# A change to a kernel

A Trainium2 kernel in Tile. Each change is traced through the code before it is run; then its result is given, and at the end why.

## The inputs

From the reference program:

~~~python
D_MODEL = 2048
BATCH = 1
SEQ = 256
DEPTH = 2
D_CONV = D_MODEL // 2
CONV_WIDTH = 31
D_POOL = D_MODEL // 2
POOL_WINDOWS = (2, 4, 8, 16)
POOL_GROUP = D_POOL // len(POOL_WINDOWS)
D_SHORT = D_MODEL
SHORT_WIDTH = 3
D_FF = -(-8 * D_MODEL // (3 * 256)) * 256
N_EVEN = (DEPTH + 1) // 2
N_ODD = DEPTH // 2
EPS = 1e-6
kernel_name = 'hybrid_conformer_pool_shortconv_block'
_drawn_inputs = setup_inputs
def setup_inputs(seed: int = 0) -> dict:
    key = jax.random.key(seed)
    ks = jax.random.split(key, 20)
    d = D_MODEL
    x = jax.random.normal(ks[0], (BATCH, SEQ, d), jnp.float32)
    mix_norm_e = 1.0 + 0.02 * jax.random.normal(ks[1], (N_EVEN, d), jnp.float32)
    w_in_e = _normal(ks[2], (N_EVEN, d, 2 * D_CONV + D_POOL), d)
    conv_w_e = _normal(ks[3], (N_EVEN, CONV_WIDTH, D_CONV), CONV_WIDTH)
    conv_b_e = 0.02 * jax.random.normal(ks[4], (N_EVEN, D_CONV), jnp.float32)
    ln_g_e = 1.0 + 0.02 * jax.random.normal(ks[5], (N_EVEN, D_CONV), jnp.float32)
    ln_b_e = 0.02 * jax.random.normal(ks[6], (N_EVEN, D_CONV), jnp.float32)
    w_pool_e = _normal(ks[7], (N_EVEN, len(POOL_WINDOWS), POOL_GROUP, POOL_GROUP), POOL_GROUP)
    pool_scale_e = 1.0 + 0.02 * jax.random.normal(ks[8], (N_EVEN, D_POOL), jnp.float32)
    w_out_e = _normal(ks[9], (N_EVEN, D_CONV + D_POOL, d), D_CONV + D_POOL)
    mix_norm_o = 1.0 + 0.02 * jax.random.normal(ks[10], (N_ODD, d), jnp.float32)
    w_in_o = _normal(ks[11], (N_ODD, d, 3 * D_SHORT), d)
    conv_w_o = _normal(ks[12], (N_ODD, SHORT_WIDTH, D_SHORT), SHORT_WIDTH)
    w_out_o = _normal(ks[13], (N_ODD, D_SHORT, d), D_SHORT)
    ffn_norm = 1.0 + 0.02 * jax.random.normal(ks[14], (DEPTH, d), jnp.float32)
    w_gate = _normal(ks[15], (DEPTH, d, D_FF), d)
    w_up = _normal(ks[16], (DEPTH, d, D_FF), d)
    w_down = _normal(ks[17], (DEPTH, D_FF, d), D_FF)
    final_norm = 1.0 + 0.02 * jax.random.normal(ks[18], (d,), jnp.float32)
    return {'x': x, 'mix_norm_e': mix_norm_e, 'w_in_e': w_in_e, 'conv_w_e': conv_w_e,
            'conv_b_e': conv_b_e, 'ln_g_e': ln_g_e, 'ln_b_e': ln_b_e, 'w_pool_e': w_pool_e,
            'pool_scale_e': pool_scale_e, 'w_out_e': w_out_e, 'mix_norm_o': mix_norm_o,
            'w_in_o': w_in_o, 'conv_w_o': conv_w_o, 'w_out_o': w_out_o, 'ffn_norm': ffn_norm,
            'w_gate': w_gate, 'w_up': w_up, 'w_down': w_down, 'final_norm': final_norm}
def setup_inputs(seed=0):
    import zlib
    import numpy as np
    out = dict(_drawn_inputs(seed))
    spreads = {}
    factors = {'mix_norm_e': 2.921,
     'ln_g_e': 19.951,
     'ln_b_e': 21.259,
     'pool_scale_e': 4.055,
     'mix_norm_o': 2.696,
     'ffn_norm': 2.831,
     'final_norm': 8.082,
     'conv_b_e': 4.981}
    for name, (base, spread) in spreads.items():
        noise = np.random.default_rng([zlib.crc32(name.encode()), seed]).standard_normal(out[name].shape)
        drawn = base * np.exp(spread * noise) if base else spread * noise
        out[name] = __import__('jax').numpy.asarray(drawn.astype(out[name].dtype))
    for name, factor in factors.items():
        out[name] = (out[name] * factor).astype(out[name].dtype)
    return out
~~~

## The kernel

This version passes the check below.

~~~python
from collections import deque
from contextlib import ExitStack, nullcontext
from functools import partial
import numpy as np
import concourse.bass as bass
import concourse.tile as tile
from concourse import mybir
from concourse._compat import with_exitstack
F32 = mybir.dt.float32
F32R = mybir.dt.float32r
AF = mybir.ActivationFunctionType
ALU = mybir.AluOpType
PSUM = bass.MemoryType.PSUM
P = 128
T = 256
D = 2048
NC = D // P
DC = 1024
NA = DC // P
FF = 5632
NF = FF // P
NH = NF // 2
CW = 31
SW = 3
EPS = 1e-6
WINDOWS = (2, 4, 8, 16)
M0_ORDER = (
    ("pool", 3), ("conv", 2), ("conv", 3), ("pool", 2), ("conv", 4), ("conv", 5), ("pool", 1),
    ("pool", 0), ("conv", 6), ("conv", 7),
)
POOL_ORDER = [i for kind, i in M0_ORDER if kind == "pool"]
POOL_CHUNKS = [2 * g + j for g in POOL_ORDER for j in range(2)]
VECS = {}
_at = 0
for _name, _n in (
    ("mix_norm_e", NC), ("mix_norm_o", NC), ("ffn_norm0", NC), ("ffn_norm1", NC),
    ("final_norm", NC), ("conv_b", NA), ("ln_g", NA), ("ln_b", NA), ("pool_scale", NA),
    ("conv_w_e", NA * CW), ("conv_w_o", NC * SW), ("identity", P),
):
    VECS[_name] = _at
    _at += _n
NVEC = _at
SECTIONS = ((1, 7), (2, 2), (2, 4), (2, 3), (2, 3), (2, 3))
SIZES = [2 * g + p for g, p in SECTIONS]
FIRST = [sum(SIZES[:i]) for i in range(len(SIZES))]
SLOT_A = max(SIZES[0::2])
SLOTS = SLOT_A + max(SIZES[1::2])
LEAD = (96,) + (0,) * len(SECTIONS)
FORMS_AT, REST_AT = 28, 70
TAIL = (0,) * (len(SECTIONS) - 1) + (30, 0)
FORMS = ("M1", "M2", "M3", "M7", "M5", "M6", "M4")
SUB_OF = {"M1": (0, 0), "M3": (1, 0), "M2": (1, 512), "M5": (2, 0), "M7": (2, 512), "M6": (3, 0), "M4": (3, 512)}
SUB_FIRST = (0, 2, 6, 10)
STEPS = 14
RUN = 14
GROUP_STEPS = 4 * STEPS
def section_order(i):
    g, p = SECTIONS[i]
    return list(range(2 * g, 2 * g + p)) + list(range(2 * g))
def window_counts(w):
    blocks = 0
    if w < len(SECTIONS):
        blocks += SECTIONS[w][1] * 2 * NC
    if w:
        blocks += SIZES[w - 1] * NC
    steps = SECTIONS[w][0] * GROUP_STEPS if w < len(SECTIONS) else 0
    return blocks, steps
def merged(w):
    blocks, steps = window_counts(w)
    inner = blocks - LEAD[w] - TAIL[w]
    kinds = [0] * LEAD[w]
    done = 0
    for b in range(inner + 1):
        upto = steps if b == inner else steps * b // inner // RUN * RUN
        kinds += [1] * (upto - done)
        done = upto
        if b < inner:
            kinds.append(0)
    return kinds + [0] * TAIL[w]
WINDOW_KINDS = [merged(w) for w in range(len(SECTIONS) + 1)]
M0_BLOCKS = 24 * NC + 16 + NC * NC
M1_BLOCKS = 48 * NC + NC * NC
KINDS = [0] * M0_BLOCKS
for _w in WINDOW_KINDS:
    KINDS += _w
KINDS += [0] * M1_BLOCKS
for _w in WINDOW_KINDS:
    KINDS += _w
P_AT = [t for t, kind in enumerate(KINDS) if not kind]
S_AT = [t for t, kind in enumerate(KINDS) if kind]
N_P = len(P_AT)
X_CHUNKS = [1] + [2] * 7 + [1]
def x_of(u):
    return X_CHUNKS[u] if u < len(X_CHUNKS) else 0
def p_units():
    sizes = [4 * n for n in X_CHUNKS]
    while sum(sizes) < N_P:
        sizes.append(min(16, N_P - sum(sizes)))
    at = 0
    for n in sizes:
        yield P_AT[at], "P", at, n
        at += n
PIECE = 8
UNITS = sorted([*p_units(), *((S_AT[i], "S", i // STEPS, 16) for i in range(0, len(S_AT), STEPS))])
UNITS = [(t, kind, at, n + 2 * x_of(u)) for u, (t, kind, at, n) in enumerate(UNITS)]
UNIT_AT = [sum(u[3] for u in UNITS[:i]) for i in range(len(UNITS))]
N_BLOCKS = sum(u[3] for u in UNITS)
def all_pieces():
    for u, (t, kind, at, n) in enumerate(UNITS):
        if kind == "P":
            x = 2 * x_of(u)
            for o in range(0, n - x, PIECE):
                yield P_AT[at + o], u, ("P", at + o), (x + o, min(PIECE, n - x - o))
        else:
            for sub, first in enumerate(SUB_FIRST):
                yield S_AT[at * STEPS + first], u, ("S", at, sub), sub
PIECES = sorted(all_pieces(), key=lambda x: x[0])
REST_AT0 = 3
LOOK = 3
LOOK_M0 = 4
AHEAD = 2
WARM = 12
KEEP = 8
XS_AT = 112
Y_AT = 16
CAT_AT = 80
SF_AT = 68
S_SHIFT = 12
W_ROOM = PIECE * P + 64
SPARE_AT = 56
SPARE = range(0, M0_BLOCKS - 64)
POOL_SPLIT = range(72, 24 * NC + 16 + 7 * NC + 8)
PRODUCTS = range(2, CW, 2)
PACE = {"dve": 3.2, "ln": 3.0, "wait": 1.0, "now": 0.0, "form": 6.0}
@with_exitstack
def block_kernel(ctx: ExitStack, tc: tile.TileContext, xT: bass.AP, xtok: bass.AP, vec: bass.AP, wall: bass.AP, out: bass.AP):
    nc = tc.nc
    const = ctx.enter_context(tc.tile_pool(name="const", bufs=1))
    act = ctx.enter_context(tc.tile_pool(name="act", bufs=1))
    wst = ctx.enter_context(tc.tile_pool(name="wst", bufs=4))
    whl = ctx.enter_context(tc.tile_pool(name="whl", bufs=5))
    tmp = ctx.enter_context(tc.tile_pool(name="tmp", bufs=2))
    ps_st = ctx.enter_context(tc.tile_pool(name="ps_st", bufs=1, space=PSUM))
    banks = {}
    loaded, ready = {}, {}
    cursor = {"token": 0, "piece": 0, "P": 0, "S": 0}
    relief = []
    def new_acc(shape=(P, T), name="acc"):
        return banks["acc"].tile(list(shape), F32, name=name, tag="acc")
    def fetch(u):
        if u < len(UNITS) and u not in loaded:
            n, off = UNITS[u][3], UNIT_AT[u] * P * P
            loaded[u] = w = wst.tile([P, 16 * P], F32, name="w")
            state_pe["dma"] = nc.sync.dma_start(w[:, : n * P], wall[off : off + n * P * P].rearrange("(p f) -> p f", p=P)).ins
    def halves_of(src, at, n, engine, spare=False):
        if spare:
            hi, lo = (banks["spare"].tile([P, W_ROOM], F32R, name=x)[:, SPARE_AT : SPARE_AT + n] for x in ("hi", "lo"))
        else:
            hi, lo = (whl.tile([P, W_ROOM], F32R, name=x)[:, at : at + n] for x in ("hi", "lo"))
        nc.scalar.copy(hi, src)
        engine.tensor_tensor(out=lo, in0=src, in1=hi, op=ALU.subtract)
        return hi, lo
    def prepare(i):
        if i >= len(PIECES):
            return
        _, u, key, what = PIECES[i]
        if key in ready:
            return
        fetch(u)
        w = loaded[u]
        if key[0] == "P":
            o, n = what
            for j in range(x_of(u)):
                norm.scale(sum(X_CHUNKS[:u]) + j, w[:, j * T : (j + 1) * T])
            engine = nc.vector
            if key[1] in POOL_SPLIT:
                if relief:
                    relief.pop()
                else:
                    engine = nc.gpsimd
            ready[key] = halves_of(w[:, o * P : (o + n) * P], 0, n * P, engine, key[1] in SPARE and i % 6 == 5)
            return
        lo, n = ((0, 512), (1024, 1024), (0, 1024), (1024, 1024))[what]
        ready[key] = halves_of(w[:, lo : lo + n], S_SHIFT, n, nc.vector)
        if what == 0:
            nc.vector.tensor_tensor(out=w[:, :1024], in0=w[:, 512:1536], in1=w[:, :1024], op=ALU.subtract)
        if what == 1:
            nc.vector.tensor_tensor(out=w[:, 1024:1536], in0=w[:, 1024:1536], in1=w[:, :512], op=ALU.subtract)
            nc.vector.tensor_tensor(out=w[:, 1536:], in0=w[:, 1024:1536], in1=w[:, 1536:], op=ALU.subtract)
    def advance():
        t, i = cursor["token"], cursor["piece"]
        while i < len(PIECES) and PIECES[i][0] <= t:
            i += 1
        look = LOOK_M0 if t < M0_BLOCKS else LOOK
        for j in range(cursor["piece"], i + look):
            prepare(j)
        if i + look <= len(PIECES):
            for u in range(PIECES[i + look - 1][1] + 1, PIECES[i + look - 1][1] + AHEAD):
                fetch(u)
        cursor["token"], cursor["piece"] = t + 1, i
    def next_block():
        assert KINDS[cursor["token"]] == 0
        advance()
        b = cursor["P"]
        cursor["P"] = b + 1
        at = max(k[1] for k in ready if k[0] == "P" and k[1] <= b)
        hi, lo = ready[("P", at)]
        for k in [k for k in ready if k[0] == "P" and k[1] < at]:
            ready.pop(k)
        o = (b - at) * P
        return hi[:, o : o + P], lo[:, o : o + P]
    def next_step():
        assert KINDS[cursor["token"]] == 1
        advance()
        i = cursor["S"]
        cursor["S"] = i + 1
        unit, step = divmod(i, STEPS)
        form, j = FORMS[step // 2], step % 2
        sub, at = SUB_OF[form]
        if step == 0:
            for k in [k for k in ready if k[0] == "S" and k[1] < unit]:
                ready.pop(k)
        hi, lo = (x[:, at + 256 * j : at + 256 * j + 256] for x in ready["S", unit, sub])
        return unit % 4, form, j, hi, lo
    queues = {name: deque() for name in ("dve", "ln", "wait")}
    credit = dict.fromkeys(queues, 0.0)
    def later(name, cost, *steps):
        queues[name].extend((cost, step) for step in steps)
    def tick():
        for name, q in queues.items():
            credit[name] = credit[name] + 1.0 if q else 0.0
            while q and credit[name] >= PACE[q[0][0]]:
                cost, step = q.popleft()
                credit[name] -= PACE[cost]
                step()
    def drain():
        while any(queues.values()):
            for q in queues.values():
                if q:
                    q.popleft()[1]()
    def product(acc, hi, lo, x, first, last):
        nc.tensor.matmul(acc, hi, x[:, :T], start=first, stop=False)
        nc.tensor.matmul(acc, hi, x[:, T:], start=False, stop=False)
        state_pe["last"] = nc.tensor.matmul(acc, lo, x[:, :T], start=False, stop=last).ins
    def matmul_chunks(xs, ks, n=1, behind=None, accs=None):
        accs = accs or [new_acc() for _ in range(n)]
        for i, k in enumerate(ks):
            first, last = i == 0, i == len(ks) - 1
            for acc in accs:
                hi, lo = next_block()
                product(acc, hi, lo, xs[:, k, :], first, last)
                tick()
            if behind is not None:
                behind(k)
        return accs
    phase = [None]
    state_pe = {}
    def split(dst, src, scale=None):
        if scale is None:
            nc.scalar.copy(dst[:, :T], src)
            nc.vector.tensor_tensor(out=dst[:, T:], in0=src, in1=dst[:, :T], op=ALU.subtract)
        else:
            nc.scalar.activation(dst[:, :T], src, AF.Copy, scale=scale)
            nc.vector.scalar_tensor_tensor(out=dst[:, T:], in0=src, scalar=scale, in1=dst[:, :T], op0=ALU.mult, op1=ALU.subtract)
    v = const.tile([P, NVEC], F32, name="v")
    def col(name, i):
        return v[:, VECS[name] + i : VECS[name] + i + 1]
    identity = v[:, VECS["identity"] :]
    h = act.tile([P, NC, T], F32, name="h")
    xs_room = act.tile([P, NC * 2 * T + 64], F32R, name="xs")
    def moving(room, at, n):
        return room[:, at // 4 : at // 4 + n * 2 * T].rearrange("p (c t) -> p c t", c=n)
    ones = const.tile([P, P], F32, name="ones")
    nc.gpsimd.memset(ones, 1.0)
    idle = ps_st.tile([P, P], F32, name="idle", tag="st")
    for _ in range(WARM):
        nc.tensor.matmul(idle, ones, ones, start=True, stop=True)
    eps = const.tile([P, 1], F32, name="eps")
    nc.gpsimd.memset(eps, EPS)
    warm = const.tile([P, 1], F32, name="warm")
    nc.scalar.activation(warm, ones[:, :1], AF.Sqrt)
    corr = const.tile([P, 4, 2, 16], F32, name="corr")
    nc.gpsimd.memset(corr, 1.0)
    for g, w in enumerate(WINDOWS):
        for t in range(w - 1):
            nc.gpsimd.memset(corr[:, g, :, t : t + 1], w / (t + 1))
    def rsqrt_of(*totals, scale, halves=False, st=None, keep=None):
        small = ps_st.tile([P, 8], F32, name="st", tag="st")
        if st is None:
            st = small[:, :2]
        for i, x in enumerate(totals):
            for j in range(2):
                mm = nc.tensor.matmul(st[:, j : j + 1], x[:, j * P : (j + 1) * P], ones[:, :1], start=i == j == 0, stop=i == len(totals) - 1, skip_group_check=True)
        if halves:
            idle = new_acc((P, P), "idle")
            with tc.issue_after(mm.ins):
                for _ in range(KEEP):
                    nc.tensor.matmul(idle, ones, ones, start=True, stop=True)
        return spread_over(small, st, scale, halves, keep)
    def spread_over(small, st, scale, halves=False, keep=None):
        var, root, e = (small[:, 2 * i : 2 * i + 2] for i in range(1, 4))
        y, yy = (tmp.tile([P, 2], F32, name=n, bufs=1) for n in ("inv", "inv2"))
        state_pe["root"] = nc.scalar.activation(root, st, AF.Sqrt, scale=scale, bias=eps).ins
        nc.vector.tensor_scalar(out=var, in0=st, scalar1=scale, scalar2=EPS, op0=ALU.mult, op1=ALU.add)
        nc.vector.reciprocal(y, root)
        nc.vector.tensor_tensor(out=yy, in0=y, in1=y, op=ALU.mult)
        nc.vector.tensor_tensor(out=e, in0=var, in1=yy, op=ALU.mult)
        nc.vector.tensor_scalar(out=e, in0=e, scalar1=-0.5, scalar2=1.5, op0=ALU.mult, op1=ALU.add)
        nc.vector.tensor_tensor(out=e, in0=e, in1=y, op=ALU.mult)
        if keep is not None:
            nc.vector.tensor_copy(out=keep, in_=e)
        diag = tmp.tile([P, T], F32, name="diag", tag="sq")
        spread = [new_acc((P, P), "half") for _ in range(2)] if halves else None
        for j in range(2):
            nc.vector.tensor_tensor(out=diag[:, j * P : (j + 1) * P], in0=identity, in1=e[:, j : j + 1].broadcast_to([P, P]), op=ALU.mult)
            if halves:
                nc.tensor.matmul(spread[j], ones, diag[:, j * P : (j + 1) * P], start=True, stop=True)
        if halves:
            return spread
        return partial(over_features, diag)
    def over_features(x):
        st = ps_st.tile([P, T], F32, name="st", tag="st")
        nc.tensor.matmul(st, ones, x, start=True, stop=True)
        return st
    class Norm:
        def __init__(self, gain, at=0, final=False):
            self.gain, self.final = gain, final
            self.xs = moving(xs_room, at, NC)
            self.sums = []
        def add(self, c):
            self.scale(c)
            self.square(c)
            if self.final:
                nc.scalar.activation(h[:, c, :], h[:, c, :], AF.Copy, scale=col(self.gain, c))
                if c == NC - 2:
                    nc.scalar.activation(warm, self.sums[0][:, :1], AF.Sqrt)
        def scale(self, c, src=None):
            if not self.final:
                split(self.xs[:, c, :], h[:, c, :] if src is None else src, col(self.gain, c))
        def square(self, c):
            if c == 0:
                self.sums.append(tmp.tile([P, T], F32, name="sumsq", bufs=1))
                nc.scalar.activation(self.sums[0], h[:, c, :], AF.Square)
                return
            sq = tmp.tile([P, T], F32, name="sq")
            nc.scalar.activation(sq, h[:, c, :], AF.Square)
            if c < NC - 1:
                nc.gpsimd.tensor_tensor(out=self.sums[0], in0=self.sums[0], in1=sq, op=ALU.add)
            else:
                self.sums.append(sq)
        def rstd(self, sums=None, keep=None, behind=False):
            spread = rsqrt_of(*self.sums, scale=1.0 / D, st=sums, keep=keep)
            def rest():
                with tc.issue_after(state_pe["last"]) if behind else nullcontext():
                    st = spread()
                r = tmp.tile([P, T], F32, name="rstd", bufs=1)
                nc.vector.tensor_copy(out=r, in_=st)
                return r
            return rest if behind else rest()
    def project(src, ks, norm=None):
        for n in range(NC):
            (acc,) = matmul_chunks(src, ks)
            nc.vector.tensor_tensor(out=h[:, n, :], in0=acc, in1=h[:, n, :], op=ALU.add)
            if norm is not None:
                norm.add(n)
    def scaled(acc, r, name):
        pool, tag, bufs = phase[0]
        s = pool.tile([P, T], F32, name=name, tag=tag or name, bufs=bufs)
        nc.vector.tensor_tensor(out=s, in0=acc, in1=r, op=ALU.mult)
        return s
    norm = Norm("mix_norm_e", XS_AT)
    xs = norm.xs
    nc.sync.dma_start(v[:, :NC], vec[:, :NC])
    def behind_weights(dst, src):
        with tc.issue_after(state_pe["dma"]):
            nc.sync.dma_start(dst, src)
    def loads_behind(k):
        if k == 1:
            behind_weights(v[:, NC:], vec[:, NC:])
        if k in (0, 4):
            j = k // 4
            rows = x0_pool.tile([P, D], F32, name="rows")
            behind_weights(rows, xtok[:, j, :])
            nc.scalar.activation(rows, rows, AF.Square, accum_out=rowsq[:, j : j + 1])
    x0 = ctx.enter_context(ExitStack())
    x0_pool = x0.enter_context(tc.tile_pool(name="x0", bufs=1))
    rowsq = const.tile([P, 2], F32, name="rowsq")
    every = range(NC)
    with tc.tile_pool(name="ps0", bufs=5, space=PSUM) as ps0, tc.tile_pool(name="m0", bufs=1) as m0, tc.tile_pool(name="ps_side", bufs=2, space=PSUM) as ps_side:
        phase[0] = m0, None, 2
        banks["acc"] = ps0
        banks["spare"] = m0
        pad = CW - 1
        a_in = m0.tile([P, NA, pad + T], F32, name="a_in")
        nc.gpsimd.memset(a_in[:, :, :pad], 0.0)
        conv = m0.tile([P, NA, T], F32, name="conv")
        cat = moving(m0.tile([P, NA * 2 * T + 128], F32R, name="cat"), CAT_AT, NA)
        total = m0.tile([P, 2, T], F32, name="total")
        sides, prods, state = {}, {}, {}
        def pair(x):
            return x.unsqueeze(1).broadcast_to([P, 2, T])
        def tap(c, k):
            if k == 0:
                sides[c] = ps_side.tile([P, 2, T], F32, name="side")
            if k + 1 in PRODUCTS:
                prods[c, k + 1] = m0.tile([P, 2, T], F32, name="prod", bufs=3)
            side = sides[c]
            for j in range(2):
                if k + 1 in PRODUCTS:
                    nc.scalar.activation(prods[c, k + 1][:, j, :], a_in[:, c + j, k + 1 : k + 1 + T], AF.Copy, scale=col("conv_w_e", (c + j) * CW + k + 1))
                src, wt, dst = a_in[:, c + j, k : k + T], col("conv_w_e", (c + j) * CW + k), side[:, j, :]
                if k == 0:
                    nc.vector.tensor_scalar(out=dst, in0=src, scalar1=wt, scalar2=col("conv_b", c + j), op0=ALU.mult, op1=ALU.add)
                elif k not in PRODUCTS:
                    nc.vector.scalar_tensor_tensor(out=dst, in0=src, scalar=wt, in1=dst, op0=ALU.mult, op1=ALU.add)
            if k in PRODUCTS:
                nc.vector.tensor_tensor(out=side, in0=side, in1=prods.pop((c, k)), op=ALU.add)
        def convolved(c):
            side = sides.pop(c)
            if c == NA - 2:
                nc.vector.tensor_tensor(out=conv[:, c:, :], in0=side, in1=pair(state["mean"]), op=ALU.subtract)
                later("ln", "now", ln_shift)
                later("ln", "ln", ln_squares, ln_rstd, *(partial(ln_out, c) for c in range(0, NA, 2)))
                return
            nc.scalar.copy(conv[:, c : c + 2, :], side)
            if c:
                nc.vector.tensor_tensor(out=total, in0=side, in1=total if c > 2 else conv[:, :2, :], op=ALU.add)
            if c == NA - 4:
                later("ln", "ln", ln_mean, *(partial(ln_center, c) for c in range(0, NA - 2, 2)))
        def convolve(c):
            later("dve", "dve", *(partial(tap, c, k) for k in range(CW)))
            later("dve", "now", partial(convolved, c))
        def ln_mean():
            state["st"] = st = ps_st.tile([P, 2 * T], F32, name="st", tag="st")
            for j in range(2):
                nc.tensor.matmul(st[:, :T], ones, total[:, j, :], start=j == 0, stop=j == 1)
            state["mean"] = mean = m0.tile([P, T], F32, name="mean", bufs=1)
            nc.scalar.activation(mean, st[:, :T], AF.Copy, scale=1.0 / (DC - 2 * P))
            nc.scalar.activation(st[:, T:], st[:, :T], AF.Copy, scale=1.0 / (DC - 2 * P))
        def ln_center(c):
            cc = conv[:, c : c + 2, :]
            nc.vector.tensor_tensor(out=cc, in0=cc, in1=pair(state["st"][:, T:]), op=ALU.subtract)
            if c == 0:
                nc.scalar.activation(total, cc, AF.Square)
            else:
                sq = m0.tile([P, 2, T], F32, name="pm", bufs=2)
                nc.scalar.activation(sq, cc, AF.Square)
                nc.gpsimd.tensor_tensor(out=total, in0=total, in1=sq, op=ALU.add)
            if c == NA - 4:
                nc.gpsimd.tensor_tensor(out=total[:, 0, :], in0=total[:, 0, :], in1=total[:, 1, :], op=ALU.add)
        def per_token(dst, x, first, last):
            for j in range(2):
                nc.tensor.matmul(dst[:, j : j + 1], x[:, j * P : (j + 1) * P], ones[:, :1], start=first and j == 0, stop=last, skip_group_check=True)
        def ln_shift():
            rest = m0.tile([P, T], F32, name="rest", bufs=1)
            nc.vector.tensor_tensor(out=rest, in0=conv[:, NA - 2, :], in1=conv[:, NA - 1, :], op=ALU.add)
            state["st"] = st = ps_st.tile([P, 2 * T], F32, name="st", tag="st")
            nc.scalar.activation(rest, rest, AF.Copy, scale=1.0 / DC)
            nc.tensor.matmul(st[:, T:], ones, rest, start=True, stop=True)
            per_token(st[:, 8:10], rest, True, True)
        def ln_squares():
            sq = m0.tile([P, 2, T], F32, name="pm", bufs=2)
            nc.scalar.activation(sq, conv[:, NA - 2 :, :], AF.Square)
            nc.vector.tensor_tensor(out=sq[:, 0, :], in0=sq[:, 0, :], in1=sq[:, 1, :], op=ALU.add)
            st = state["st"]
            per_token(st[:, :2], total[:, 0, :], True, False)
            per_token(st[:, :2], sq[:, 0, :], False, True)
            shift = tmp.tile([P, 2], F32, name="var", bufs=1)
            nc.vector.tensor_copy(out=shift, in_=st[:, 8:10])
            nc.vector.tensor_tensor(out=shift, in0=st[:, 8:10], in1=shift, op=ALU.mult)
            nc.vector.scalar_tensor_tensor(out=st[:, :2], in0=st[:, :2], scalar=1.0 / DC, in1=shift, op0=ALU.mult, op1=ALU.subtract)
            for c in range(0, NA, 2):
                cc = conv[:, c : c + 2, :]
                nc.vector.tensor_tensor(out=cc, in0=cc, in1=pair(st[:, T:]), op=ALU.subtract)
        def ln_rstd():
            st = state["st"]
            state["rstd"] = spread_over(st, st[:, :2], 1.0)()
        def ln_out(c):
            cc = conv[:, c : c + 2, :]
            nc.vector.tensor_tensor(out=cc, in0=cc, in1=pair(state["rstd"]), op=ALU.mult)
            for j in range(2):
                nc.scalar.activation(conv[:, c + j, :], conv[:, c + j, :], AF.Silu, scale=col("ln_g", c + j), bias=col("ln_b", c + j))
            dst = cat[:, c : c + 2, :]
            nc.scalar.copy(dst[:, :, :T], cc)
            nc.vector.tensor_tensor(out=dst[:, :, T:], in0=cc, in1=dst[:, :, :T], op=ALU.subtract)
        def gated(acc_v, acc_g, c):
            gate = scaled(acc_g, r, "gate")
            nc.scalar.activation(gate, gate, AF.Sigmoid)
            val = acc_v
            nc.vector.tensor_tensor(out=val, in0=val, in1=r, op=ALU.mult)
            nc.vector.tensor_tensor(out=a_in[:, c, pad:], in0=val, in1=gate, op=ALU.mult)
            if c % 2:
                convolve(c - 1)
        first = matmul_chunks(xs, every, n=4, behind=loads_behind)
        rest = norm.rstd(rowsq, behind=True)
        for at in (0, NC // 2):
            behind_weights(h[:, at : at + NC // 2, :], xT[:, at : at + NC // 2, :])
        with tc.issue_after(state_pe["root"]):
            nc.scalar.activation(warm, rowsq[:, :1], AF.Sigmoid)
        def rest_behind(k):
            nonlocal r
            if k == REST_AT0:
                r = rest()
                for c in range(2):
                    gated(first[2 * c], first[2 * c + 1], c)
        r = None
        early = matmul_chunks(xs, every, behind=rest_behind)
        early += matmul_chunks(xs, every, accs=[ps_side.tile([P, 2, T], F32, name="side")[:, 0, :]])
        pp = 15
        def pooled(g, accs=None):
            w = WINDOWS[g]
            xp = m0.tile([P, 2, pp + T], F32, name="xp", bufs=2)
            nc.gpsimd.memset(xp[:, :, :pp], 0.0)
            less = m0.tile([P, 2, T], F32, name="pm", bufs=2)
            for j in range(2):
                acc = accs[j] if accs else matmul_chunks(xs, every)[0]
                nc.vector.tensor_tensor(out=xp[:, j, pp:], in0=acc, in1=r, op=ALU.mult)
                nc.scalar.activation(less[:, j, :], xp[:, j, pp:], AF.Copy, scale=-float(w))
            cur, step = xp, 1
            while step < w:
                nxt = m0.tile([P, 2, pp + T], F32, name="sw", bufs=2)
                lo = pp - (w - 2 * step)
                nc.gpsimd.tensor_tensor(out=nxt[:, :, lo:], in0=cur[:, :, lo:], in1=cur[:, :, lo - step : pp + T - step], op=ALU.add)
                cur, step = nxt, 2 * step
            nc.gpsimd.tensor_tensor(out=cur[:, :, pp : pp + w - 1], in0=cur[:, :, pp : pp + w - 1], in1=corr[:, g, :, : w - 1], op=ALU.mult)
            nc.gpsimd.tensor_tensor(out=less, in0=cur[:, :, pp:], in1=less, op=ALU.add)
            dst = cat[:, 2 * g : 2 * g + 2, :]
            nc.scalar.activation(dst[:, :, :T], less, AF.Copy, scale=1.0 / w)
            nc.vector.scalar_tensor_tensor(out=dst[:, :, T:], in0=less, scalar=1.0 / w, in1=dst[:, :, :T], op0=ALU.mult, op1=ALU.subtract)
            relief.append(1)
        for kind, i in M0_ORDER:
            if kind == "pool":
                pooled(i, early)
                early = None
                continue
            (acc_v,) = matmul_chunks(xs, every)
            (acc_g,) = matmul_chunks(xs, every)
            gated(acc_v, acc_g, i)
        for g in POOL_ORDER:
            for j in range(2):
                (acc,) = matmul_chunks(cat, range(2 * g, 2 * g + 2))
                split(xs[:, 2 * g + j, :], acc, col("pool_scale", 2 * g + j))
        project(xs, POOL_CHUNKS)
        drain()
        norm = Norm("ffn_norm0", XS_AT)
        project(cat, range(NA), norm)
    def s_forms(room, norm, scratch, k):
        f = scratch[:, k % 4 * 4 * P : (k % 4 + 1) * 4 * P].rearrange("p (q t) -> p q t", q=4)
        for i in range(2):
            nc.scalar.activation(f[:, 2 * i : 2 * i + 2, :], h[:, 2 * k + i, :].rearrange("p (j t) -> p j t", j=2), AF.Copy, scale=col(norm.gain, 2 * k + i))
        a11, a21, a12, a22 = (f[:, q, :] for q in range(4))
        nc.vector.tensor_tensor(out=a22, in0=a21, in1=a22, op=ALU.add)
        nc.vector.tensor_tensor(out=a21, in0=a11, in1=a21, op=ALU.subtract)
        nc.vector.tensor_tensor(out=a11, in0=a22, in1=a11, op=ALU.subtract)
        nc.vector.tensor_tensor(out=a12, in0=a12, in1=a11, op=ALU.subtract)
        nc.scalar.copy(room[:, k, 0], f)
        nc.vector.tensor_tensor(out=room[:, k, 1], in0=f, in1=room[:, k, 0], op=ALU.subtract)
    def swiglu(norm, following, at):
        with tc.tile_pool(name="ffn", bufs=1) as fp:
            phase[0] = fp, "ev", 8
            y = moving(fp.tile([P, SLOTS * 2 * T + 128], F32R, name="y"), at, SLOTS)
            sf = fp.tile([P, 8 * 2 * 4 * P + 128], F32R, name="sf")[:, SF_AT : SF_AT + 8 * 2 * 4 * P]
            sf = sf.rearrange("p (k l q t) -> p k l q t", k=8, l=2, q=4)
            rtok = fp.tile([P, 2], F32, name="rtok")
            state = {}
            first_block = cursor["P"]
            def rstd():
                state["rest"] = norm.rstd(keep=rtok, behind=True)
            def token_sums():
                scratch = wst.tile([P, 16 * P], F32, name="w")
                for k in range(8):
                    later("wait", "form", partial(s_forms, sf, norm, scratch, k))
            def ev(name):
                return fp.tile([P, T], F32, name=name, tag="ev", bufs=8)
            def stationary(form, k):
                if form in ("M1", "M2", "M4"):
                    c, t = {"M1": (0, 0), "M2": (1, 0), "M4": (1, P)}[form]
                    x = norm.xs[:, 2 * k + c, :]
                    return x[:, t : t + P], x[:, T + t : T + t + P]
                q = {"M6": 0, "M7": 1, "M3": 2, "M5": 3}[form]
                return sf[:, k, 0, q, :], sf[:, k, 1, q, :]
            def turned(slot, ya, yb):
                bank = new_acc((P, 2, T))
                for t, part in enumerate((ya, yb)):
                    for c in range(2):
                        nc.tensor.transpose(bank[:, c, t * P : (t + 1) * P], part[:, c * P : (c + 1) * P], identity)
                dst = y[:, slot : slot + 2, :]
                nc.scalar.copy(dst[:, :, :T], bank)
                nc.vector.tensor_tensor(out=dst[:, :, T:], in0=bank, in1=dst[:, :, :T], op=ALU.subtract)
            def combine(form, slot):
                A, B, C, E = state["banks"]
                add = nc.vector.tensor_tensor
                if form == "M2":
                    state["a"], state["c11"] = ev("a"), ev("c11")
                    nc.scalar.copy(state["a"], A[:, :T])
                    add(out=state["c11"], in0=A[:, T:], in1=state["a"], op=ALU.add)
                elif form == "M6":
                    state["v"] = ev("v")
                    a, v_ = state["a"], state["v"]
                    add(out=a, in0=C[:, T:], in1=a, op=ALU.add)
                    add(out=v_, in0=B[:, :T], in1=a, op=ALU.add)
                    add(out=a, in0=B[:, T:], in1=a, op=ALU.add)
                    add(out=v_, in0=C[:, :T], in1=v_, op=ALU.add)
                elif form == "M4":
                    a, c11, v_, c21 = state["a"], state["c11"], state["v"], ev("c21")
                    add(out=c21, in0=a, in1=E, op=ALU.subtract)
                    add(out=a, in0=C[:, :T], in1=a, op=ALU.add)
                    for j, (gate, up) in enumerate(((c11, v_), (c21, a))):
                        r1 = rtok[:, j : j + 1]
                        nc.scalar.activation(gate, gate, AF.Silu, scale=r1)
                        nc.vector.scalar_tensor_tensor(out=up, in0=up, scalar=r1, in1=gate, op0=ALU.mult, op1=ALU.mult)
                    pending.append((cursor["token"] + 20, partial(turned, slot, v_, a)))
            place = {"M1": (0, 0), "M2": (0, T), "M3": (1, 0), "M7": (1, T), "M5": (2, 0), "M6": (2, T), "M4": (3, 0)}
            def s_stream(w):
                base = SLOT_A * (w % 2)
                for g in range(SECTIONS[w][0]):
                    for i in range(GROUP_STEPS):
                        yield
                        unit, form, j, hi, lo = next_step()
                        if i == 0:
                            state["banks"] = [banks["s"].tile([P, 2 * T if q < 3 else T], F32, name=f"s{q}") for q in range(4)]
                        b, o = place[form]
                        acc = state["banks"][b][:, o : o + T]
                        xh, xl = stationary(form, 2 * unit + j)
                        first = unit == 0 and j == 0 and o == 0
                        last = unit == 3 and j == 1
                        nc.tensor.matmul(acc, xh, hi, start=first, stop=False, skip_group_check=True)
                        nc.tensor.matmul(acc, xl, hi, start=False, stop=False, skip_group_check=True)
                        nc.tensor.matmul(acc, xh, lo, start=False, stop=last, skip_group_check=True)
                        if last:
                            combine(form, base + 2 * g)
            def p_stream(w):
                if w < len(SECTIONS):
                    g, p = SECTIONS[w]
                    base = SLOT_A * (w % 2)
                    jobs, held = 0, []
                    def gate_of(pair, acc):
                        gate = scaled(acc, state["r"], "gate")
                        nc.scalar.activation(gate, gate, AF.Silu)
                        pair.append(gate)
                    def up_of(pair, c, acc):
                        up = scaled(acc, state["r"], "val")
                        nc.vector.tensor_tensor(out=up, in0=up, in1=pair[0], op=ALU.mult)
                        split(y[:, base + c, :], up)
                    for c in range(2 * g, 2 * g + p):
                        pair = []
                        for half in range(2):
                            if w == 0 and jobs in (3, 4):
                                acc = banks["s"].tile([P, 2 * T], F32, name=f"s{jobs - 3}")[:, :T]
                            else:
                                acc = new_acc()
                            for k in every:
                                yield
                                product(acc, *next_block(), norm.xs[:, k, :], k == 0, k == NC - 1)
                                at = cursor["P"] - first_block
                                if w == 0 and at == FORMS_AT:
                                    token_sums()
                                if w == 0 and at == REST_AT:
                                    state["r"] = state["rest"]()
                                    while held:
                                        held.pop(0)()
                            jobs += 1
                            if w == 0 and jobs == 1:
                                rstd()
                            evict = partial(up_of, pair, c, acc) if half else partial(gate_of, pair, acc)
                            if "r" in state:
                                evict()
                            else:
                                held.append(evict)
                if w:
                    base, order = SLOT_A * ((w - 1) % 2), section_order(w - 1)
                    for n in range(NC):
                        acc = new_acc()
                        for i, c in enumerate(order):
                            yield
                            product(acc, *next_block(), y[:, base + c, :], i == 0, i == len(order) - 1)
                        nc.vector.tensor_tensor(out=h[:, n, :], in0=acc, in1=h[:, n, :], op=ALU.add)
                        if w == len(SECTIONS) and following is not None:
                            following.add(n)
            for w, kinds in enumerate(WINDOW_KINDS):
                streams = [p_stream(w), s_stream(w) if w < len(SECTIONS) else iter(())]
                for stream in streams:
                    next(stream, None)
                for kind in kinds:
                    next(streams[kind], None)
                    tick()
                    while pending and pending[0][0] <= cursor["token"]:
                        pending.pop(0)[1]()
                assert all(next(stream, "end") == "end" for stream in streams)
            assert not pending
    pending = []
    x0.close()
    banks["acc"] = ctx.enter_context(tc.tile_pool(name="ps", bufs=3, space=PSUM))
    banks["s"] = ctx.enter_context(tc.tile_pool(name="ps_s", bufs=1, space=PSUM))
    after = Norm("mix_norm_o", XS_AT)
    swiglu(norm, after, Y_AT)
    norm = Norm("ffn_norm1", XS_AT)
    with tc.tile_pool(name="m1", bufs=1) as m1:
        phase[0] = m1, None, 2
        z = moving(m1.tile([P, NC * 2 * T + 128], F32R, name="z"), Y_AT, NC)
        pad = SW - 1
        r = None
        for c in range(NC):
            (acc_c,) = matmul_chunks(after.xs, every)
            if r is None:
                r = after.rstd()
            cg = scaled(acc_c, r, "gate")
            (acc_v,) = matmul_chunks(after.xs, every)
            vv = scaled(acc_v, r, "val")
            cv = m1.tile([P, pad + T], F32, name="cv", bufs=2)
            nc.gpsimd.memset(cv[:, :pad], 0.0)
            nc.vector.tensor_tensor(out=cv[:, pad:], in0=cg, in1=vv, op=ALU.mult)
            wc = VECS["conv_w_o"] + c * SW
            co = m1.tile([P, T], F32, name="co", bufs=2)
            nc.vector.tensor_scalar(out=co, in0=cv[:, :T], scalar1=v[:, wc : wc + 1], scalar2=None, op0=ALU.mult)
            for k in range(1, SW):
                nc.vector.scalar_tensor_tensor(out=co, in0=cv[:, k : k + T], scalar=v[:, wc + k : wc + k + 1], in1=co, op0=ALU.mult, op1=ALU.add)
            (acc_b,) = matmul_chunks(after.xs, every)
            bg = scaled(acc_b, r, "pv")
            nc.vector.tensor_tensor(out=bg, in0=bg, in1=co, op=ALU.mult)
            split(z[:, c, :], bg)
        project(z, every, norm)
    last = Norm("final_norm", final=True)
    swiglu(norm, last, Y_AT)
    halves = rsqrt_of(*last.sums, scale=1.0 / D, halves=True)
    with tc.tile_pool(name="fin", bufs=1) as fin:
        res = fin.tile([P, 2, NC, P], F32, name="res")
        start = None
        for j, pieces in enumerate((((0, 2), (2, 6), (8, 8)), ((0, 8), (8, 6), (14, 2)))):
            for at, n in pieces:
                with tc.issue_after(start) if start is not None else nullcontext():
                    part = h[:, at : at + n, j * P : (j + 1) * P]
                    by = halves[j].unsqueeze(1).broadcast_to([P, n, P])
                    start = nc.vector.tensor_tensor(out=res[:, j, at : at + n, :], in0=part, in1=by, op=ALU.mult).ins
                nc.sync.dma_start(out[:, j, at : at + n, :], res[:, j, at : at + n, :])
def _blocks(w):
    k, n = w.shape
    return w.reshape(k // P, P, n // P, P).transpose(2, 0, 1, 3)
def _cols(a):
    return a.reshape(-1, P).T
def _layout(i):
    parts, fours = [], []
    def put(b):
        parts.append(b.reshape(-1, P, P))
    e = _blocks(i["w_in_e"][0])
    put(np.stack([e[0], e[NA], e[1], e[NA + 1]], axis=1))
    for kind, c in M0_ORDER:
        if kind == "pool":
            put(e[2 * NA + 2 * c : 2 * NA + 2 * c + 2])
        else:
            put(e[c])
            put(e[NA + c])
    for g in POOL_ORDER:
        put(_blocks(i["w_pool_e"][0, g]))
    o = _blocks(i["w_out_e"][0])
    put(o[:, [NA + c for c in POOL_CHUNKS]])
    put(o[:, :NA])
    def ffn(layer):
        g, u, d = (_blocks(i[n][layer]) for n in ("w_gate", "w_up", "w_down"))
        wide = [i[n][layer].reshape(4, 2, 2, P, FF) for n in ("w_gate", "w_up")]
        for w in range(len(SECTIONS) + 1):
            if w < len(SECTIONS):
                groups, p = SECTIONS[w]
                s = slice(FIRST[w] + 2 * groups, FIRST[w] + 2 * groups + p)
                put(np.stack([g[s], u[s]], axis=1))
                for q in range(groups):
                    s = slice((FIRST[w] + 2 * q) * P, (FIRST[w] + 2 * q + 2) * P)
                    gate, up = (x[..., s] for x in wide)
                    four = np.stack([gate[:, :, 0], up[:, :, 0], up[:, :, 1], gate[:, :, 1]], axis=1)
                    fours.append(four.transpose(0, 3, 1, 2, 4).reshape(4, P, 16 * P))
            if w:
                put(d[:, [FIRST[w - 1] + c for c in section_order(w - 1)]])
    ffn(0)
    m = _blocks(i["w_in_o"][0]).reshape(3, NC, NC, P, P)
    put(np.stack([m[1], m[2], m[0]], axis=1))
    put(_blocks(i["w_out_o"][0]))
    ffn(1)
    wall = np.empty(N_BLOCKS * P * P, np.float32)
    blocks = np.concatenate(parts)
    fours = np.concatenate(fours)
    xT = i["x"][0].T.reshape(NC, P, T).transpose(1, 0, 2)
    for u, ((_, kind, first, n), at) in enumerate(zip(UNITS, UNIT_AT)):
        unit = wall[at * P * P : (at + n) * P * P].reshape(P, n * P)
        if kind == "P":
            chunks, done = x_of(u), sum(X_CHUNKS[:u])
            unit[:, : chunks * T].reshape(P, chunks, T)[:] = xT[:, done : done + chunks]
            unit.reshape(P, n, P)[:, 2 * chunks :] = blocks[first : first + n - 2 * chunks].transpose(1, 0, 2)
        else:
            unit[:] = fours[first]
    vec = np.concatenate(
        [
            _cols(i["mix_norm_e"][0]), _cols(i["mix_norm_o"][0]), _cols(i["ffn_norm"][0]), _cols(i["ffn_norm"][1]),
            _cols(i["final_norm"]), _cols(i["conv_b_e"][0]), _cols(i["ln_g_e"][0]), _cols(i["ln_b_e"][0]),
            _cols(i["pool_scale_e"][0]),
            i["conv_w_e"][0].reshape(CW, NA, P).transpose(2, 1, 0).reshape(P, -1),
            i["conv_w_o"][0].reshape(SW, NC, P).transpose(2, 1, 0).reshape(P, -1),
            np.eye(P, dtype=np.float32),
        ],
        axis=1,
    )
    xtok = i["x"][0].reshape(2, P, D).transpose(1, 0, 2)
    return {"xT": np.ascontiguousarray(xT), "xtok": np.ascontiguousarray(xtok), "vec": np.ascontiguousarray(vec), "wall": wall}
def kernel(**inputs):
    import concourse.bacc as _bacc
    from concourse.bass_utils import run_bass_kernel_spmd as _run
    arrays = _layout({k: np.asarray(a) for k, a in inputs.items()})
    nc = _bacc.Bacc("TRN2", target_bir_lowering=False, num_devices=1)
    args = [nc.dram_tensor(f"in_{n}", a.shape, F32, kind="ExternalInput").ap() for n, a in arrays.items()]
    args.append(nc.dram_tensor("out_0", (P, 2, NC, P), F32, kind="ExternalOutput").ap())
    with tile.TileContext(nc, schedule_with_timeline_sim=True) as tc:
        block_kernel(tc, *args)
    r = _run(nc, [{f"in_{n}": a for n, a in arrays.items()}], core_ids=[0])
    got = np.asarray(r.results[0]["out_0"])
    return np.ascontiguousarray(got.transpose(1, 3, 2, 0)).reshape(1, T, D)
~~~

## The check

Each version is built for the chip and then run in the instruction-level simulator with its race detector on. The run must end, and the outputs must be finite and agree with the reference within bounds. A version can fail by a data race, a semaphore race, a deadlock, NaN or inf, wrong values, a read of memory that it has not written, or a refusal by the build. The simulator fills memory that was never written with NaN and refuses most reads of bytes that still belong to an earlier tile. Tile gives a tile its slot at its first write; tiles of one tag take their slots in the order in which the code first writes them, while other ready work may be reordered; a deadlock over slots is found when the kernel is built.

## Change 1, to the kernel above

~~~diff
--- before.py
+++ after.py
@@ -377,14 +377,18 @@
     def loads_behind(k):
         if k == 1:
             behind_weights(v[:, NC:], vec[:, NC:])
-        if k in (0, 4):
-            j = k // 4
-            rows = x0_pool.tile([P, D], F32, name="rows")
-            behind_weights(rows, xtok[:, j, :])
-            nc.scalar.activation(rows, rows, AF.Square, accum_out=rowsq[:, j : j + 1])
+        if k == 4:
+            square_rows(1)
+    def square_rows(j):
+        rows = x0_pool.tile([P, D], F32, name="rows")
+        behind_weights(rows, xtok[:, j, :])
+        nc.scalar.activation(rows, rows, AF.Square, accum_out=rowsq[:, j : j + 1])
     x0 = ctx.enter_context(ExitStack())
     x0_pool = x0.enter_context(tc.tile_pool(name="x0", bufs=1))
     rowsq = const.tile([P, 2], F32, name="rowsq")
+    for u in range(5):
+        fetch(u)
+    square_rows(0)
     every = range(NC)
     with tc.tile_pool(name="ps0", bufs=5, space=PSUM) as ps0, tc.tile_pool(name="m0", bufs=1) as m0, tc.tile_pool(name="ps_side", bufs=2, space=PSUM) as ps_side:
         phase[0] = m0, None, 2
~~~

### Trace

1. The diff, in order.
   - `loads_behind`: the branch `if k in (0, 4)` becomes `if k == 4: square_rows(1)`. The `k == 1` load of `v[:, NC:]` stays.
   - New `square_rows(j)`: the former body. It touches tag `rows` of pool `x0` (bufs=1, SBUF), `xtok[:, j, :]` and `rowsq[:, j : j + 1]`, on SP and ScalarE.
   - New `for u in range(5): fetch(u)`: touches tag `w` of `wst` (bufs=4), `wall`, `loaded` and `state_pe["dma"]`.
   - New `square_rows(0)`, after the `rowsq` tile is made and before pools `ps0`, `m0` and `ps_side` open.

2. Names at the moved calls. `fetch` reads `UNITS`, `UNIT_AT`, `loaded`, `wst` and `state_pe`. `state_pe = {}` stands above the constants, so it exists by then. `square_rows` reads `x0_pool` and `rowsq`, both assigned just before the loop, and `behind_weights`, defined above `loads_behind`. `state_pe["dma"]` has been set by `fetch(4)` when `behind_weights` reads it. `fetch` does not touch `banks`, which is still empty. Every name is bound.

3. Sizes of the five units. `X_CHUNKS = [1] + [2] * 7 + [1]` gives P units of 4, 8, 8, 8, 8 blocks. `UNITS` adds `2 * x_of(u)`: 6, 12, 12, 12, 12. `KINDS` begins with `M0_BLOCKS` zeros and `UNITS` is sorted by token, so units 0..4 are these P units. Each DMA writes `w[:, : n * P]`, at most 1536 of 2048 columns. Later readers take `w[:, j*T:(j+1)*T]` and `w[:, o*P:(o+n)*P]`: for unit 0, columns 0:256 and 256:768, of 768 written; for unit 4, 0:512 and 512:1536, of 1536 written. Nothing unwritten is read.

4. Order of `w` tiles before the change. At token 0, `advance` finds i=1, and `look` is 4, so `prepare(0)` to `prepare(4)` run. Each of these pieces is a whole unit, so fetches run 0, 1, 2, 3, 4 with each unit's readers between. Then `range(4 + 1, 4 + AHEAD)` fetches unit 5. After the change, 0..4 are fetched at the start, `prepare` meets `u in loaded` and skips, and unit 5 follows as before. The sequence of first writes for tag `w` is unchanged, and no unit is loaded twice.

5. Does the fifth fetch against four slots deadlock? Units 0..3 take the four slots. The write of unit 4 needs unit 0's slot, freed when all of unit 0's accessors have run. Those accessors are now written in the code after `fetch(4)`: `norm.scale(0, w[:, :256])`, meaning one `nc.scalar.activation` and one `nc.vector.scalar_tensor_tensor`, then `nc.scalar.copy(hi, src)` and the VectorE subtract into `lo`. Their needs are the data of `fetch(0)`, the gains from `nc.sync.dma_start(v[:, :NC], ...)` (coded before the loop), `xs_room`, and the first `hi`/`lo` slots of `whl` (bufs=5). None needs unit 4, `rows` or `rowsq`. There is no data cycle through the slot.

6. Could an engine's order close the cycle instead? SP: the loads of `v[:, :NC]` and units 0..3 come before unit 4, and no DMA behind unit 4 feeds unit 0's readers. ScalarE: the Square of `rows` stands in the code before unit 0's `activation` and `copy`. It needs the `rows` DMA, which `tc.issue_after(state_pe["dma"])` puts behind unit 4's DMA, which needs the slot. In strict code order on ScalarE this would be a ring: Square, `rows` DMA, unit 4, release of unit 0, activation of unit 0, which sits behind Square. Code order binds first writes within a tag, however; other ready work may be reordered. When unit 4 is blocked, the `rows` DMA and Square are not ready, while unit 0's readers are. They go first, the slot is freed, and unit 4 follows. `issue_after` adds an edge only to instructions traced inside its block, and Square lies outside the `with`, so no extra edge pins ScalarE. The ring depends on an order that nothing imposes.

7. Does an earlier first write of another tag depend on Square? Square writes `rows` in place and `rowsq`, a const tile with its own tag. The `hi`, `lo` and `w` tags are unaffected. `rows` for j=0 is first written before `rows` for j=1 in both versions; the second waits for Square 0 because bufs=1. Square 0 waits only for its DMA. At k==4 the second DMA is ordered behind whichever weight fetch is last by then. That fetch's slot depends on readers already traced in `prepare`, none of which reads `rows`.

8. Race on the recycled slot. Unit 4's DMA overwrites bytes that ScalarE and VectorE read for unit 0. DMA completion and engine completion are unrelated by queue, so a semaphore is needed. The release depends on all accessors, including those traced later, and the slot is given only at the first write, so unit 4 waits on the ScalarE and VectorE finishes. `key[1] in POOL_SPLIT` begins at 72, so GpSimd does not read these units.

9. `rowsq` completeness. `norm.rstd(rowsq, behind=True)` is called after the k loop; `norm.sums` is empty, and `st` is `rowsq`. Column 0 comes from `square_rows(0)`, column 1 from `square_rows(1)` at k=4, since `matmul_chunks` runs k=0..15 and calls `behind(k)` each time. Both are written before `nc.scalar.activation(root, st, AF.Sqrt, ...)`, with tracked dependencies. Each accumulates 2048 squares of one token, as before, and the scale `1.0 / D` matches.

10. Operands and space. The DMA into `rows` is F32 to F32 from SP, which needs no cast. Square with an accumulator output on SBUF is the same instruction as before. `x0` still holds one 8 KiB-per-partition tile; it opens before `m0` and closes after it. `wst`, `whl` and PSUM have unchanged sizes. The `warm` Sqrt before and Sigmoid after keep their dependencies; a changed ScalarE order costs at most table loads, since loads are placed before each activation that needs one.

11. Matmul groups. `first` still takes four `acc` tiles from `ps0` and each group keeps its `start`/`stop` flags. No matmul was added or removed, and no PSUM bank changes hands.

12. Weighing. The values computed are the same, and the data edges remain. The riskiest access is unit 4's write into unit 0's slot, traced before unit 0 is read, together with Square standing ahead of those reads in code. It is closed by `prepare`'s reads needing only `fetch(0)` and `v[:, :NC]`, and by slots being given at the first write after release. The remaining doubt is a build deadlock if ScalarE's work were not reordered around the blocked Square. The forecast is a pass.

Verdict before the run: it passes the check (chance of passing: 77 in 100).

### Result

The version passed the check. It also gave the right result on a Trainium2 chip.

## Why change 1 passed

A near version read memory that it had not written, or went out of bounds:

~~~text
RuntimeError: Attempt to read data for sbuf tensor rowsq_127 (id: 13) accessed memory that's partially uninitialized
~~~

From that version to this one:

~~~diff
--- before.py
+++ after.py
@@ -387,4 +387,7 @@
     x0_pool = x0.enter_context(tc.tile_pool(name="x0", bufs=1))
     rowsq = const.tile([P, 2], F32, name="rowsq")
+    for u in range(5):
+        fetch(u)
+    square_rows(0)
     every = range(NC)
     with tc.tile_pool(name="ps0", bufs=5, space=PSUM) as ps0, tc.tile_pool(name="m0", bufs=1) as m0, tc.tile_pool(name="ps_side", bufs=2, space=PSUM) as ps_side:
~~~

The easiest break is the first column of `rowsq`. The edit takes `k == 0` out of `loads_behind`, where `if k == 4:` with `square_rows(1)` is left. `rowsq[:, 0:1]` then has one possible writer, the early call `square_rows(0)`, through `accum_out=rowsq[:, j : j + 1]`. Later `norm.rstd(rowsq, behind=True)` passes both columns as `st` to the Sqrt activation and to the `tensor_scalar` that makes `var`.

The near version lacks `square_rows(0)`, so only column 1 is filled. Its message, "sbuf tensor rowsq_127" being "partially uninitialized", fits that exactly. The reader is not named; likely it is one of those two. The rule, no read of unwritten bytes, comes from the check and the message.

The second risk is `fetch(4)` in front of unit 0's readers, with four `wst` slots. Those readers need only unit 0's data and `v[:, :NC]`, and `square_rows(0)` holds no slot that they need. The Square lies outside the `tc.issue_after` block and can be issued after them. The build succeeded.

The trace in hindsight. The forecast was right. Step 9 decided it: it names the writer of each `rowsq` column before the Sqrt reads them, the fact that the near version's message confirms. Recounted: units of 6, 12, 12, 12, 12 blocks, 1536 columns at most, fetches 0 to 4 and then 5, `POOL_SPLIT` from 72, one 8192-byte `rows` tile per partition. The result settles the doubt left open in steps 6 and 12: the build found no slot deadlock with the Square traced before unit 0's readers. Step 12 ranked that slot above the moved `rowsq` write; the near run shows the latter was an equally direct way to fail. The actual ScalarE order is not printed.

To carry over. When an initial loop trip's work is hoisted out of a callback, check that every column of the shared accumulator tile still has a writer before the first whole-tile read. Where prefetches exceed the pool's slots, check also that the first slot's readers need nothing queued behind the blocked fetch.
